# A change to a kernel

A Trainium2 kernel in raw Bass. Each change is traced through the code before it is run; then its result is given, and at the end why.

## The inputs

From the reference program:

~~~python
D_MODEL = 1024
BATCH = 1
SEQ = 512
DEPTH = 1
MEM_LEN = 256
MLA_HEADS = 8
MLA_Q_RANK = 384
MLA_KV_RANK = 256
MLA_NOPE = 64
MLA_ROPE = 32
MLA_V = 64
Q_BLOCK = 128
RET_HEADS = 4
RET_DK = 128
RET_DV = 128
RET_CHUNK = 128
MIX_WIDTH = MLA_HEADS * MLA_V + RET_HEADS * RET_DV
IN_WIDTHS = (MLA_Q_RANK, MLA_KV_RANK, MLA_ROPE,
             RET_HEADS * RET_DK, RET_HEADS * RET_DK, RET_HEADS * RET_DV, RET_HEADS * RET_DV)
IN_WIDTH = sum(IN_WIDTHS)
IN_SPLITS = tuple(int(s) for s in np.cumsum(IN_WIDTHS)[:-1])
X_HEADS = 4
X_HEAD_DIM = D_MODEL // X_HEADS
PEER_KEYS = 128
PEER_EXPERTS = PEER_KEYS * PEER_KEYS
PEER_HEADS = 8
PEER_TOPK = 16
PEER_DKEY = 256
PEER_BLOCK = 128
ROPE_BASE = 10000.0
EPS = 1e-6
NEG = -1e30
kernel_name = "hymba_mla_retention_peer_block"
_drawn_inputs = setup_inputs
def setup_inputs(seed: int = 0) -> dict:
    key = jax.random.key(seed)
    ks = jax.random.split(key, 24)
    f32 = jnp.float32
    def nrm(k, shape, scale):
        return jax.random.normal(k, shape, f32) * scale
    def gain(k, shape):
        return 1.0 + 0.02 * jax.random.normal(k, shape, f32)
    L = DEPTH
    return {
        "x": nrm(ks[0], (BATCH, SEQ, D_MODEL), 1.0),
        "mem": nrm(ks[1], (BATCH, MEM_LEN, D_MODEL), 1.0),
        "g_mix": gain(ks[2], (L, D_MODEL)),
        "w_in": nrm(ks[3], (L, D_MODEL, IN_WIDTH), D_MODEL ** -0.5),
        "g_q_lora": gain(ks[4], (L, MLA_Q_RANK)),
        "w_uq": nrm(ks[5], (L, MLA_Q_RANK, MLA_HEADS * (MLA_NOPE + MLA_ROPE)), MLA_Q_RANK ** -0.5),
        "g_kv_lora": gain(ks[6], (L, MLA_KV_RANK)),
        "w_ukv": nrm(ks[7], (L, MLA_KV_RANK, MLA_HEADS * (MLA_NOPE + MLA_V)), MLA_KV_RANK ** -0.5),
        "g_ret_gn": gain(ks[8], (L, RET_HEADS * RET_DV)),
        "w_o": nrm(ks[9], (L, MIX_WIDTH, D_MODEL), MIX_WIDTH ** -0.5),
        "g_xattn": gain(ks[10], (L, D_MODEL)),
        "g_mem": gain(ks[11], (L, D_MODEL)),
        "w_xq": nrm(ks[12], (L, D_MODEL, D_MODEL), D_MODEL ** -0.5),
        "w_xkv": nrm(ks[13], (L, D_MODEL, 2 * D_MODEL), D_MODEL ** -0.5),
        "w_xo": nrm(ks[14], (L, D_MODEL, D_MODEL), D_MODEL ** -0.5),
        "g_ffn": gain(ks[15], (L, D_MODEL)),
        "w_pq": nrm(ks[16], (L, D_MODEL, PEER_HEADS * PEER_DKEY), D_MODEL ** -0.5),
        "sub_keys": nrm(ks[17], (L, 2, PEER_KEYS, PEER_DKEY // 2), (PEER_DKEY // 2) ** -0.5),
        "u_experts": nrm(ks[18], (L, PEER_EXPERTS, D_MODEL), D_MODEL ** -0.5),
        "v_experts": nrm(ks[19], (L, PEER_EXPERTS, D_MODEL), PEER_HEADS ** -0.5),
        "g_final": gain(ks[20], (D_MODEL,)),
    }
def setup_inputs(seed=0):
    import zlib
    import numpy as np
    out = dict(_drawn_inputs(seed))
    spreads = {}
    factors = {'g_q_lora': 6.967,
     'g_kv_lora': 5.881,
     'g_ret_gn': 3.401,
     'g_xattn': 6.751,
     'g_mem': 5.644,
     'g_final': 8.702,
     'g_ffn': 8.0}
    for name, (base, spread) in spreads.items():
        noise = np.random.default_rng([zlib.crc32(name.encode()), seed]).standard_normal(out[name].shape)
        drawn = base * np.exp(spread * noise) if base else spread * noise
        out[name] = __import__('jax').numpy.asarray(drawn.astype(out[name].dtype))
    for name, factor in factors.items():
        out[name] = (out[name] * factor).astype(out[name].dtype)
    return out
~~~

## The kernel

This version passes the check below. Parts that the changes do not touch are left out, as marked.

~~~python
from contextlib import ExitStack
import numpy as np
import concourse.bass as bass
from concourse import mybir
P = 128
ALU = mybir.AluOpType
ACT = mybir.ActivationFunctionType
AX = mybir.AxisListType
F32 = mybir.dt.float32
U32 = mybir.dt.uint32
SEQ, D = 512, 1024
NBLK = SEQ // P
GROUPS = ((0,), (1,), (2, 3))
GMAX = max(len(g) for g in GROUPS)
DC = D // P
H, NOPE, ROPE, VD = 8, 64, 32, 64
QK = NOPE + ROPE
QR, KVR = 384, 256
RH, RD = 4, 128
MEM = 256
MT = MEM // P
XH, XD = 4, 256
PH, KEYS, TOPK = 8, 128, 16
CW = 256
W_SLOTS = 4
ROWS = 8
BANKS = 6
HEAD_STEPS = 2 * TOPK + 1
LAG = 2
EPS = 1e-6
NEG = -1e30
LOW = -3.0e38
MLA_SCALE = QK ** -0.5
X_SCALE = XD ** -0.5
CONST = {}
# ... lines 36 to 41 left out
CONST_W = _at
# ... lines 43 to 54 left out
    scale = RD ** -0.5
# ... lines 56 to 82 left out
    for g, blocks in enumerate(GROUPS):
# ... lines 84 to 88 left out
def nth(item, b, items):
    blocks = next(g for g in GROUPS if b in g)
    return items * blocks[0] + item * len(blocks) + b - blocks[0] + 1
def hooks(g):
    return len(GROUPS[g]) * (H + RH + XH + PH) + 8
def share(g, i, total):
    n = hooks(g)
    return range(i * total // n, (i + 1) * total // n)
class Signal:
    def __init__(self, sem):
        self.sem, self.n = sem, 0
class Tile:
    def __init__(self, ap, full, free, use):
        self.ap, self.full, self.free = ap, (full, use), (free, use)
def build_trunk(nc, t, out, consts):
    chunks = chunk_list()
    chunk_no = {key: n for n, key in enumerate(chunks)}
    norms = norm_list()
    norm_no = {key: n for n, key in enumerate(norms)}
    with ExitStack() as ctx:
        def sb(name, shape, dt=F32):
            return ctx.enter_context(nc.sbuf_tensor(name, shape, dt))
        def sem(name):
            return ctx.enter_context(nc.semaphore(name))
        banks = [ctx.enter_context(nc.psum_tensor(f"bank{k}", [P, 512], F32)) for k in range(8)]
        cst = sb("cst", [P, CONST_W])
        h_sb = sb("h_sb", [P, NBLK, D])
# ... lines 116 to 123 left out
        rows = sb("rows", [P, ROWS, D])
# ... lines 125 to 133 left out
        mem_t = rows[:, 2 + MT:4 + MT, :].rearrange("p a (c n) -> p (a c) n", n=MEM)
        stage_u = sb("stage_u", [P, TOPK], U32)
        stage_v = sb("stage_v", [P, TOPK], U32)
        dots = sb("dots", [P, TOPK])
        acts = sb("acts", [P, TOPK])
        pick_w = sb("pick_w", [P, TOPK])
        ssq = sb("ssq", [P, len(norms)])
# ... lines 141 to 156 left out
        def cut(*shape):
            n = int(np.prod(shape))
            ap = scratch[:, at[0]:at[0] + n]
            at[0] += n
            assert at[0] <= 5216
            names = "abc"[:len(shape)]
            if len(shape) == 1:
                return ap
            return ap.rearrange(f"p ({' '.join(names)}) -> p {' '.join(names)}",
                                **dict(zip(names, shape)))
# ... lines 167 to 181 left out
        ret_sig = cut(RD)
        at[0] = 0
        xq_t = cut(2, 2, GMAX * P)
        rest = cut(KEYS)
        cand = cut(TOPK, TOPK)
        cand2 = cut(TOPK * TOPK)
        hit = cut(TOPK, TOPK)
        hit2 = cut(TOPK, TOPK)
        key_s = cut(2, TOPK)
        best = cut(TOPK)
        soft = cut(TOPK)
        picked = cut(2, TOPK)
        small = cut(8)
        key_i = sb("key_i", [P, 2, TOPK], U32)
        best_c = sb("best_c", [P, TOPK], U32)
        split = sb("split", [P, 2, TOPK], U32)
        def const(name):
            a, b = CONST[name]
            return cst[:, a:b]
        ident = const("ident")
# ... lines 202 to 210 left out
        row_in = [sem(f"row_in{s}") for s in range(ROWS)]
# ... lines 212 to 215 left out
        dve_step = Signal(sem("dve_step"))
# ... lines 217 to 237 left out
        best_ready = Signal(sem("best_ready"))
        soft_ready = Signal(sem("soft_ready"))
        expert_ready = Signal(sem("expert_ready"))
        stage_step = sem("stage_step")
        row_used = sem("row_used")
        row_claimed = sem("row_claimed")
        gelu_ready = sem("gelu_ready")
        weights_ready = sem("weights_ready")
        t_ready = Signal(sem("t_ready"))
        out_ready = Signal(sem("out_ready"))
        tiles = {}
        uses = [0] * 8
        turn = [0, 0]
        chunk_freed = {}
        def tile(*name):
            return tiles[name]
        block = ctx.enter_context(nc.Block())
        @block.tensor
        def _(pe):
            def open_tile(name, long_lived=False):
                if long_lived:
                    k = BANKS + turn[1] % (8 - BANKS)
                    turn[1] += 1
                else:
                    k = turn[0] % BANKS
                    turn[0] += 1
                if uses[k]:
                    pe.wait_ge(bank_free[k], uses[k])
                uses[k] += 1
                tiles[name] = Tile(banks[k], bank_full[k], bank_free[k], uses[k])
                return tiles[name]
            def turn_over(tl, src, n, rows_out=P):
                for i in range(n):
                    ins = pe.transpose(tl.ap[0:rows_out, i * P:(i + 1) * P], src(i), ident)
                ins.then_inc(tl.full[0], 1)
# ... lines 273 to 277 left out
            def release(g, kind, n, tl):
                chunk_freed[(g, kind, n)] = tl.full
            def left_operand(kind, blocks, done, value):
                for j, b in enumerate(blocks):
                    pe.wait_ge(done.sem, value(b))
                    for i in range(2):
                        tl = open_tile((kind, b, i))
                        turn_over(tl, lambda c: mix[:, j, (4 * i + c) * P:(4 * i + c + 1) * P], 4)
            def rows_product(g, kind, n, width, blocks, tag, src):
                w = weights(g, kind, n)
                for j, b in enumerate(blocks):
                    if n == 0:
                        pe.wait_ge(*tile(src, b, 1).free)
                    tl = open_tile((tag, n, b))
                    for c in range(DC):
                        ins = pe.matmul(tl.ap[:, 0:width], a_t[:, c, j * P:(j + 1) * P], w[:, c, 0:width],
                                        start=c == 0, stop=c == DC - 1)
                    ins.then_inc(tl.full[0], 1)
                release(g, kind, n, tl)
# ... lines 297 to 332 left out
            for g, blocks in enumerate(GROUPS):
# ... lines 334 to 400 left out
                                ins.then_inc(to.full[0], 1)
                        if g == 0 and h < 2 * XH:
                            memory_product(h)
                items = [(h, b) for h in range(RH) for b in blocks]
                for n in range(len(items) + 2):
                    if n < len(items):
                        h, b = items[n]
# ... lines 408 to 443 left out
                        tl = open_tile(("r_s", h, b))
                        pe.matmul(tl.ap[:, 0:P], ret_qk_t[:, k, RD:2 * RD], ret_qk_t[:, k, 0:RD],
                                  start=True, stop=True).then_inc(tl.full[0], 1)
                left_operand("out_t", blocks, mixed, lambda b: b + 1)
                for c in range(4):
                    rows_product(g, "o", c, CW, blocks, "wo", "out_t")
                left_operand("x_t", blocks, normed, lambda b: norm_no[("x", b)] + 1)
                items = [(h, b) for h in range(XH) for b in blocks]
                for n in range(len(items) + LAG):
                    if n < len(items):
# ... lines 454 to 473 left out
                            ins = pe.matmul(tl.ap[:, 0:XD], probs_t[:, i % 2, m * P:(m + 1) * P],
                                            xv[:, m, h * XD:(h + 1) * XD], start=m == 0, stop=m == MT - 1)
                        ins.then_inc(tl.full[0], 1)
                left_operand("xo_t", blocks, x_out, lambda b: nth(XH - 1, b, XH))
                for c in range(4):
                    rows_product(g, "xo", c, CW, blocks, "wxo", "xo_t")
                left_operand("f_t", blocks, normed, lambda b: norm_no[("ffn", b)] + 1)
                for h in range(PH + 1):
                    if h < PH:
                        columns_product(g, "pq", h, blocks, ("pq", g), "f_t")
# ... lines 484 to 490 left out
                                                xq_t[:, (h - 1) % 2, i, j * P:(j + 1) * P], sk[:, i, :],
                                                start=True, stop=True)
                            ins.then_inc(tl.full[0], 1)
        @block.sync
        def _(sp):
            def rows_of(gain):
                return gain.rearrange("(a n) -> a n", a=1)
            sp.dma_start(h_sb[:, 0, :], t["x"][0, 0:P, :]).then_inc(x_in[0], 16)
            sp.dma_start(cst[:, :], consts).then_inc(const_in, 16)
            def gain(dst, src):
                sp.dma_start(dst, src.partition_broadcast(P)).then_inc(gains_in, 16)
            gain(g_mix[:, :], t["g_mix"][0])
            def load_chunk(no):
                g, kind, n = chunks[no]
                slot = no % W_SLOTS
                if no >= W_SLOTS:
                    sp.wait_ge(*chunk_freed[chunks[no - W_SLOTS]])
                dst = w_ring[:, slot, :].rearrange("p (c n) -> p c n", c=DC)
                if kind == "uq":
                    w = t["w_uq"][0].rearrange("(c p) n -> p c n", p=P)
                    dst = w_ring[:, slot, 0:3 * 384].rearrange("p (c n) -> p c n", c=3)
                    parts = [(dst[:, 0:1, :], w[:, 0:1, n * 384:(n + 1) * 384]),
                             (dst[:, 1:3, :], w[:, 1:3, n * 384:(n + 1) * 384])]
                elif kind == "ukv":
                    w = t["w_ukv"][0].rearrange("(c p) n -> p c n", p=P)
                    dst = w_ring[:, slot, :].rearrange("p (c n) -> p c n", c=2)
                    parts = [(dst[:, i, :], w[:, i, :]) for i in range(2)]
                elif kind in ("qk", "vg"):
                    w = t["w_in"][0].rearrange("(c p) n -> p c n", p=P)
                    first = QR + KVR + ROPE + (0 if kind == "qk" else 2 * RH * RD) + n * RD
                    parts = [(dst[:, :, i * RD:(i + 1) * RD],
                              w[:, :, first + i * RH * RD:first + i * RH * RD + RD]) for i in range(2)]
                else:
                    name, first, width = {
                        "in": ("w_in", n * CW, min(CW, QR + KVR + ROPE - n * CW)),
                        "o": ("w_o", n * CW, CW), "xk": ("w_xkv", n * CW, CW),
                        "xv": ("w_xkv", D + n * CW, CW), "xq": ("w_xq", n * CW, CW),
                        "xo": ("w_xo", n * CW, CW), "pq": ("w_pq", n * CW, CW)}[kind]
                    w = t[name][0].rearrange("(c p) n -> p c n", p=P)
                    parts = [(dst[:, i:i + 4, 0:width], w[:, i:i + 4, first:first + width]) for i in (0, 4)]
                for d, s in parts:
                    sp.dma_start(d, s).then_inc(w_in_slot[slot], 16)
            for no in range(W_SLOTS):
                load_chunk(no)
            for m in range(MT):
                sp.dma_start(mem_rows[:, m, :], t["mem"][0, m * P:(m + 1) * P, :]).then_inc(mem_in, 16)
            sp.dma_start(t_cur[:, :], t["g_mem"][0].partition_broadcast(P)).then_inc(g_mem_in, 16)
            sp.dma_start(rows[:, 1, 0:2 * P].rearrange("k (p d) -> k p d", p=2),
                         t["sub_keys"][0].rearrange("p k d -> k p d")).then_inc(sub_in, 16)
            gain(g_q[:, :], t["g_q_lora"][0])
            gain(g_kv[:, :], t["g_kv_lora"][0])
            gain(g_ret[:, :], t["g_ret_gn"][0])
            gain(g_x[:, :], t["g_xattn"][0])
            gain(g_ffn[:, :], t["g_ffn"][0])
            for b in range(1, NBLK):
                sp.dma_start(h_sb[:, b, :], t["x"][0, b * P:(b + 1) * P, :]).then_inc(x_in[b], 16)
            for no in range(W_SLOTS, len(chunks)):
                load_chunk(no)
            sp.wait_ge(normed.sem, norm_no[("mix", NBLK - 1)] + 1)
            sp.dma_start(g_mix[:, :], t["g_final"].partition_broadcast(P)).then_inc(g_fin_in, 16)
            for b in range(NBLK):
                sp.wait_ge(out_ready.sem, b + 1)
                sp.dma_start(out[0, b * P:(b + 1) * P, :], rows[:, b, :]).then_inc(out_done, 16)
            sp.wait_ge(out_done, 16 * NBLK)
        @block.scalar
        def _(act):
            def link(ins, sig=act_step):
                ins.then_inc(sig.sem, 1)
                sig.n += 1
                act.wait_ge(sig.sem, sig.n)
            def empty(tl, dst, src):
                nc.scalar.activation(dst, src, ACT.Copy).then_inc(tl.free[0], 1)
                act.wait_ge(*tl.free)
            def square_root(kind, b, src, junk):
                n = norm_no[(kind, b)]
                link(nc.scalar.activation(junk, src, ACT.Square, accum_out=ssq[:, n:n + 1]))
                link(nc.scalar.activation(std[:, n:n + 1], ssq[:, n:n + 1], ACT.Sqrt, bias=eps, scale=1.0 / D),
                     std_ready)
            def left_operand(kind, blocks):
                for j, b in enumerate(blocks):
                    for i in range(2):
                        tl = tile(kind, b, i)
                        act.wait_ge(*tl.full)
                        empty(tl, a_t[:, 4 * i:4 * i + 4, j * P:(j + 1) * P],
                              tl.ap[:, :].rearrange("p (c n) -> p c n", c=4))
            def gelu(n):
                act.wait_ge(row_used, ROWS + n * 2 * TOPK + TOPK)
                nc.scalar.activation(acts[:, :], dots[:, :], ACT.Gelu).then_inc(gelu_ready, 1)
                act.wait_ge(gelu_ready, n + 1)
            place = [0]
            def hook(g):
                if g == 0:
                    return
                blocks_before = GROUPS[g - 1]
                steps = share(g, place[0] % hooks(g), len(blocks_before) * PH * HEAD_STEPS)
                place[0] = place[0] + 1 if place[0] + 1 < hooks(g) else 0
                for step in steps:
                    if step % HEAD_STEPS == TOPK:
                        gelu(blocks_before[0] * PH + step // HEAD_STEPS)
            act.wait_ge(const_in, 16)
            for g, blocks in enumerate(GROUPS):
                nb = len(blocks)
# ... lines 593 to 680 left out
                for n in range(len(items) + 1):
                    if n < len(items):
# ... lines 683 to 689 left out
                        if n >= 1:
                            act.wait_ge(ret_gated.sem, nth(*items[n - 1], RH))
                        link(nc.scalar.activation(ret_e, ret_in[:, k, 3 * RD:], ACT.Exp, scale=-1.0), ret_exp)
                        hook(g)
                    if n >= 1:
                        h, b = items[n - 1]
                        k = (n - 1) % 3
# ... lines 697 to 700 left out
                        tl = tile("r_t", h, b)
                        act.wait_ge(*tl.full)
                        empty(tl, ret_qk_t[:, k, :], tl.ap[:, 0:2 * RD])
                for j, b in enumerate(blocks):
                    act.wait_ge(gn_var.sem, b + 1)
                    link(nc.scalar.activation(gn_s[:, 1, :], gn_s[:, 0, :], ACT.Sqrt, bias=eps), gn_std)
                left_operand("out_t", blocks)
# ... lines 708 to 754 left out
                            link(nc.scalar.activation(soft, best, ACT.Exp, bias=small[:, 0:1],
                                                      accum_out=small[:, 1:2]), soft_ready)
                            hook(g)
            with act.Fori(GROUPS[-1][0] * PH, NBLK * PH) as n:
                gelu(n)
            for b in range(NBLK):
                act.wait_ge(weights_ready, NBLK * PH)
                act.wait_ge(row_used, ROWS + 2 * TOPK * PH * NBLK)
                square_root("fin", b, h_sb[:, b, :], mix[:, 0, :])
        @block.vector
        def _(dve):
            def link(ins, sig=dve_step):
                ins.then_inc(sig.sem, 1)
                sig.n += 1
                dve.wait_ge(sig.sem, sig.n)
            def last_read(ins, tl):
                ins.then_inc(tl.free[0], 1)
                dve.wait_ge(*tl.free)
            def spread(ap, *shape):
                return ap.to_broadcast([P, *shape])
            def norm(kind, b, src, dst, gain):
                n = norm_no[(kind, b)]
                dve.wait_ge(std_ready.sem, n + 1)
                link(nc.vector.reciprocal(rstd[:, n:n + 1], std[:, n:n + 1]))
                nc.vector.scalar_tensor_tensor(dst, src, rstd[:, n:n + 1], gain, ALU.mult, ALU.mult)\
                    .then_inc(normed.sem, 1)
                dve.wait_ge(normed.sem, n + 1)
            def rotate(x, dst, cos, sin, n, half, sig):
                a = rot_a[:, 0:n * 2 * half].rearrange("p (n t f) -> p n t f", n=n, t=2)
                b = rot_b[:, 0:n * 2 * half].rearrange("p (n t f) -> p n t f", n=n, t=2)
                c4 = cos.unsqueeze(1).unsqueeze(1).to_broadcast([P, n, 2, half])
                s4 = sin.unsqueeze(1).unsqueeze(1).to_broadcast([P, n, 2, half])
                link(nc.vector.tensor_tensor(a, x, c4, ALU.mult))
                link(nc.vector.tensor_tensor(b, x, s4, ALU.mult))
                link(nc.vector.tensor_tensor(dst[:, :, 0, :], a[:, :, 0, :], b[:, :, 1, :], ALU.subtract))
                link(nc.vector.tensor_tensor(dst[:, :, 1, :], b[:, :, 0, :], a[:, :, 1, :], ALU.add), sig)
# ... lines 791 to 798 left out
                        sig.n += 1
                    hook(g)
            def expert_step(n, b, step):
                per_head = 16 * (2 * TOPK // ROWS)
                if step < TOPK:
                    k = step
                    s = k % ROWS
                    dve.wait_ge(row_in[s], n * per_head + 16 * (k // ROWS + 1))
                    nc.vector.tensor_tensor_reduce(out=rows[:, s, :], in0=rows[:, s, :], in1=t_cur[:, :], scale=1.0,
                                                   scalar=0.0, op0=ALU.mult, op1=ALU.add,
                                                   accum_out=dots[:, k:k + 1]).then_inc(row_used, 1)
                elif step == TOPK:
                    dve.wait_ge(gelu_ready, n + 1)
                    g_n = gate[:, n, :] if isinstance(n, int) else gate[:, bass.ds(n, 1), :].rearrange("p a k -> p (a k)")
                    nc.vector.tensor_tensor(pick_w[:, :], acts[:, :], g_n, ALU.mult).then_inc(weights_ready, 1)
                    dve.wait_ge(weights_ready, n + 1)
                else:
                    k = step - TOPK - 1
                    s = k % ROWS
                    dve.wait_ge(row_in[s], n * per_head + 16 * ((TOPK + k) // ROWS + 1))
                    nc.vector.scalar_tensor_tensor(h_sb[:, b, :], rows[:, s, :], pick_w[:, k:k + 1], h_sb[:, b, :],
                                                   ALU.mult, ALU.add).then_inc(row_used, 1)
                    dve.wait_ge(row_used, ROWS + n * (2 * TOPK) + TOPK + k + 1)
            place = [0]
            def hook(g):
                if g == 0:
                    return
                first = GROUPS[g - 1][0]
                steps = share(g, place[0], len(GROUPS[g - 1]) * PH * HEAD_STEPS)
                place[0] = place[0] + 1 if place[0] + 1 < hooks(g) else 0
                for step in steps:
                    n = first * PH + step // HEAD_STEPS
                    if step % (PH * HEAD_STEPS) == 0:
                        expert_tokens(n // PH)
                    expert_step(n, n // PH, step % HEAD_STEPS)
            def expert_tokens(b):
                n = norm_no[("ffn", b)]
                link(nc.vector.scalar_tensor_tensor(t_cur[:, :], h_sb[:, b, :], rstd[:, n:n + 1], g_ffn[:, :],
                                                    ALU.mult, ALU.mult), t_ready)
            def choose(h, b):
                tl = tile("ps", h, b)
                dve.wait_ge(*tl.full)
                for p in range(2):
                    s = tl.ap[:, p * KEYS:(p + 1) * KEYS]
                    link(nc.vector.max(key_s[:, p, 0:8], s))
                    link(nc.vector.match_replace(rest, key_s[:, p, 0:8], s, LOW))
                    link(nc.vector.max(key_s[:, p, 8:16], rest))
                    link(nc.vector.max_index(key_i[:, p, 8:16], key_s[:, p, 8:16], rest))
                    ins = nc.vector.max_index(key_i[:, p, 0:8], key_s[:, p, 0:8], s)
                    if p == 0:
                        link(ins)
                    else:
                        last_read(ins, tl)
                link(nc.vector.tensor_tensor(cand, key_s[:, 0, :].unsqueeze(2).to_broadcast([P, TOPK, TOPK]),
                                             key_s[:, 1, :].unsqueeze(1).to_broadcast([P, TOPK, TOPK]), ALU.add))
                pairs = cand.rearrange("p a b -> p (a b)")
                link(nc.vector.max(best[:, 0:8], pairs))
                link(nc.vector.match_replace(cand2, best[:, 0:8], pairs, LOW))
                link(nc.vector.max(best[:, 8:16], cand2))
                link(nc.vector.tensor_scalar(small[:, 0:1], best[:, 0:1], -1.0, None, ALU.mult), best_ready)
                link(nc.vector.max_index(best_c[:, 0:8], best[:, 0:8], pairs))
                link(nc.vector.max_index(best_c[:, 8:16], best[:, 8:16], cand2))
                link(nc.vector.tensor_scalar(split[:, 0, :], best_c[:, :], 4, None, ALU.logical_shift_right))
                link(nc.vector.tensor_scalar(split[:, 1, :], best_c[:, :], 15, None, ALU.bitwise_and))
                for p in range(2):
                    link(nc.vector.tensor_tensor(hit, split[:, p, :].unsqueeze(2).to_broadcast([P, TOPK, TOPK]),
                                                 const("iota").unsqueeze(1).to_broadcast([P, TOPK, TOPK]),
                                                 ALU.is_equal))
                    link(nc.vector.tensor_tensor(hit2, hit, key_i[:, p, :].unsqueeze(1).to_broadcast([P, TOPK, TOPK]),
                                                 ALU.mult))
                    link(nc.vector.tensor_reduce(picked[:, p, :], hit2, AX.X, ALU.add))
                dve.wait_ge(soft_ready.sem, nth(h, b, PH))
                link(nc.vector.reciprocal(small[:, 2:3], small[:, 1:2]))
                link(nc.vector.tensor_scalar(gate[:, b * PH + h, :], soft, small[:, 2:3], None, ALU.mult))
                link(nc.vector.scalar_tensor_tensor(expert[:, b * PH + h, :], picked[:, 0, :], float(KEYS),
                                                    picked[:, 1, :], ALU.mult, ALU.add), expert_ready)
            dve.sem_inc(row_used, ROWS)
            dve.wait_ge(const_in, 16)
            for g, blocks in enumerate(GROUPS):
                nb = len(blocks)
# ... lines 879 to 1013 left out
                        choose(h, b)
                        hook(g)
            for b in GROUPS[-1]:
                expert_tokens(b)
                with dve.Fori(b * PH, (b + 1) * PH) as n:
                    for step in range(HEAD_STEPS):
                        expert_step(n, b, step)
            dve.wait_ge(g_fin_in, 16)
            for b in range(NBLK):
                norm("fin", b, h_sb[:, b, :], rows[:, b, :], g_mix[:, :])
                dve.sem_inc(out_ready.sem, 1)
        @block.gpsimd
        def _(pool):
            def gathers(n):
                for kind, (stage, table) in enumerate(((stage_u, t["u_experts"]), (stage_v, t["v_experts"]))):
                    nc.gpsimd.tensor_copy(stage[:, :], expert[:, bass.ds(n, 1), :].rearrange("p a k -> p (a k)"))\
                        .then_inc(stage_step, 1)
                    pool.wait_ge(stage_step, 2 * n + kind + 1)
                    for k in range(TOPK):
                        s = k % ROWS
                        pool.wait_ge(row_used, n * 2 * TOPK + kind * TOPK + k + 1)
                        pool.sem_inc(row_claimed, 1)
                        nc.gpsimd.indirect_dma_start(
                            rows[:, s, :], None, table[0],
                            bass.IndirectOffsetOnAxis(ap=stage[:, k:k + 1], axis=0)).then_inc(row_in[s], 16)
            for blocks in GROUPS:
                for j, b in enumerate(blocks):
                    with pool.Fori(b * PH, (b + 1) * PH) as n:
                        pool.wait_ge(expert_ready.sem, (n - b * PH) * len(blocks) + (blocks[0] * PH + j + 1))
                        gathers(n)
def r_count(h, b):
    n = 0
    for blocks in GROUPS:
# ... lines 1047 to 1053 left out
_INS = ["x", "mem", "g_mix", "w_in", "g_q_lora", "w_uq", "g_kv_lora", "w_ukv", "g_ret_gn", "w_o", "g_xattn", "g_mem",
        "w_xq", "w_xkv", "w_xo", "g_ffn", "w_pq", "sub_keys", "u_experts", "v_experts", "g_final"]
def kernel(**inputs):
# ... lines 1057 to 1060 left out
    for name in _INS:
        a = np.ascontiguousarray(inputs[name])
        arrays[f"in_{name}"] = a
        t[name] = nc.dram_tensor(f"in_{name}", a.shape, mybir.dt.from_np(a.dtype), kind="ExternalInput").ap()
    arrays["in_consts"] = constants()
    consts = nc.dram_tensor("in_consts", (P, CONST_W), F32, kind="ExternalInput").ap()
    out = nc.dram_tensor("out_0", (1, SEQ, D), F32, kind="ExternalOutput").ap()
# ... lines 1068 to 1071 left out
~~~

## The check

Each version is built for the chip and then run in the instruction-level simulator with its race detector on. The run must end, and the outputs must be finite and agree with the reference within bounds. A version can fail by a data race, a semaphore race, a deadlock, NaN or inf, wrong values, a read of memory that it has not written, or a refusal by the build. The simulator fills memory that was never written with NaN and refuses most reads of bytes that still belong to an earlier tile.

## Change 1, to the kernel above

~~~diff
--- before.py
+++ after.py
@@ -24,8 +24,14 @@
 CW = 256
 W_SLOTS = 4
 ROWS = 8
-BANKS = 6
+BANKS = 5
+SUM_BANK = 6
 HEAD_STEPS = 2 * TOPK + 1
+DVE_ROWS = TOPK + TOPK // 2
+PE_ROWS = TOPK // 2
+DIAGS = 4
+PER_HEAD = 16 * (2 * TOPK // ROWS)
+EARLY = 4
 LAG = 2
 EPS = 1e-6
 NEG = -1e30
@@ -89,11 +95,34 @@
 def nth(item, b, items):
     blocks = next(g for g in GROUPS if b in g)
     return items * blocks[0] + item * len(blocks) + b - blocks[0] + 1
-def hooks(g):
-    return len(GROUPS[g]) * (H + RH + XH + PH) + 8
-def share(g, i, total):
-    n = hooks(g)
-    return range(i * total // n, (i + 1) * total // n)
+SHARES = {"mla": 1.0, "ret": 2.0, "add": 1.3, "x": 2.0, "choose": 2.0}
+def step_plan():
+    plan = {}
+    places = []
+    for g, blocks in enumerate(GROUPS):
+        nb = len(blocks)
+        kinds = (["mla"] * (H * nb) + ["ret"] * (RH * nb) + ["add"] * 4 + ["x"] * (XH * nb) + ["add"] * 4
+                 + ["choose"] * (PH * nb))
+        places.append([(g, i, SHARES[k] * (nb if k == "add" else 1)) for i, k in enumerate(kinds)])
+        for i in range(len(kinds)):
+            plan[(g, i)] = range(0)
+    for g, blocks in enumerate(GROUPS):
+        chosen = PH * len(blocks)
+        where = places[g][-chosen + len(blocks):]
+        heads = PH * len(blocks)
+        if g + 1 < len(GROUPS):
+            where = where + places[g + 1][:-PH * len(GROUPS[g + 1])]
+        else:
+            heads = EARLY
+        total = heads * HEAD_STEPS
+        first = blocks[0] * PH * HEAD_STEPS
+        whole, seen, done = sum(w for *_, w in where), 0.0, 0
+        for gg, i, w in where:
+            seen += w
+            upto = round(total * seen / whole)
+            plan[(gg, i)] = range(first + done, first + upto)
+            done = upto
+    return plan
 class Signal:
     def __init__(self, sem):
         self.sem, self.n = sem, 0
@@ -105,6 +134,8 @@
     chunk_no = {key: n for n, key in enumerate(chunks)}
     norms = norm_list()
     norm_no = {key: n for n, key in enumerate(norms)}
+    plan = step_plan()
+    loop_from = GROUPS[-1][0] * PH + EARLY
     with ExitStack() as ctx:
         def sb(name, shape, dt=F32):
             return ctx.enter_context(nc.sbuf_tensor(name, shape, dt))
@@ -134,6 +165,7 @@
         mem_t = rows[:, 2 + MT:4 + MT, :].rearrange("p a (c n) -> p (a c) n", n=MEM)
         stage_u = sb("stage_u", [P, TOPK], U32)
         stage_v = sb("stage_v", [P, TOPK], U32)
+        diag = sb("diag", [P, DIAGS, P])
         dots = sb("dots", [P, TOPK])
         acts = sb("acts", [P, TOPK])
         pick_w = sb("pick_w", [P, TOPK])
@@ -182,11 +214,11 @@
         ret_sig = cut(RD)
         at[0] = 0
         xq_t = cut(2, 2, GMAX * P)
-        rest = cut(KEYS)
+        rest = cut(2, KEYS)
         cand = cut(TOPK, TOPK)
         cand2 = cut(TOPK * TOPK)
-        hit = cut(TOPK, TOPK)
-        hit2 = cut(TOPK, TOPK)
+        hit = cut(2, TOPK, TOPK)
+        hit2 = cut(2, TOPK, TOPK)
         key_s = cut(2, TOPK)
         best = cut(TOPK)
         soft = cut(TOPK)
@@ -239,7 +271,10 @@
         soft_ready = Signal(sem("soft_ready"))
         expert_ready = Signal(sem("expert_ready"))
         stage_step = sem("stage_step")
-        row_used = sem("row_used")
+        dve_used = sem("dve_used")
+        pe_used = sem("pe_used")
+        diag_ready = sem("diag_ready")
+        sum_taken = Signal(sem("sum_taken"))
         row_claimed = sem("row_claimed")
         gelu_ready = sem("gelu_ready")
         weights_ready = sem("weights_ready")
@@ -247,7 +282,7 @@
         out_ready = Signal(sem("out_ready"))
         tiles = {}
         uses = [0] * 8
-        turn = [0, 0]
+        turn = [0]
         chunk_freed = {}
         def tile(*name):
             return tiles[name]
@@ -256,8 +291,7 @@
         def _(pe):
             def open_tile(name, long_lived=False):
                 if long_lived:
-                    k = BANKS + turn[1] % (8 - BANKS)
-                    turn[1] += 1
+                    k = BANKS
                 else:
                     k = turn[0] % BANKS
                     turn[0] += 1
@@ -266,6 +300,27 @@
                 uses[k] += 1
                 tiles[name] = Tile(banks[k], bank_full[k], bank_free[k], uses[k])
                 return tiles[name]
+            def expert_step(n, b, step, start=False, stop=False):
+                k = step - TOPK - 1
+                if k < 0 or k % 2 == 0:
+                    return
+                s = k % ROWS
+                pe.wait_ge(diag_ready, n * PE_ROWS + k // 2 + 1)
+                pe.wait_ge(row_in[s], n * PER_HEAD + 16 * ((TOPK + k) // ROWS + 1))
+                for i in range(2):
+                    ins = pe.matmul(banks[SUM_BANK + i][:, :], diag[:, k // 2 % DIAGS, :],
+                                    rows[:, s, i * 512:(i + 1) * 512], start=start, stop=stop)
+                ins.then_inc(pe_used, 1)
+            place = [0]
+            def hook(g):
+                for at_step in plan[(g, place[0])]:
+                    n, step = divmod(at_step, HEAD_STEPS)
+                    b, first_k, last_k = n // PH, TOPK + 2, 2 * TOPK
+                    start = n % PH == 0 and step == first_k
+                    if start and b:
+                        pe.wait_ge(sum_taken.sem, b)
+                    expert_step(n, b, step, start, n % PH == PH - 1 and step == last_k)
+                place[0] = place[0] + 1 if (g, place[0] + 1) in plan else 0
             def turn_over(tl, src, n, rows_out=P):
                 for i in range(n):
                     ins = pe.transpose(tl.ap[0:rows_out, i * P:(i + 1) * P], src(i), ident)
@@ -401,6 +456,8 @@
                                 ins.then_inc(to.full[0], 1)
                         if g == 0 and h < 2 * XH:
                             memory_product(h)
+                        if h < H:
+                            hook(g)
                 items = [(h, b) for h in range(RH) for b in blocks]
                 for n in range(len(items) + 2):
                     if n < len(items):
@@ -444,9 +501,12 @@
                         tl = open_tile(("r_s", h, b))
                         pe.matmul(tl.ap[:, 0:P], ret_qk_t[:, k, RD:2 * RD], ret_qk_t[:, k, 0:RD],
                                   start=True, stop=True).then_inc(tl.full[0], 1)
+                    if n < len(items):
+                        hook(g)
                 left_operand("out_t", blocks, mixed, lambda b: b + 1)
                 for c in range(4):
                     rows_product(g, "o", c, CW, blocks, "wo", "out_t")
+                    hook(g)
                 left_operand("x_t", blocks, normed, lambda b: norm_no[("x", b)] + 1)
                 items = [(h, b) for h in range(XH) for b in blocks]
                 for n in range(len(items) + LAG):
@@ -474,9 +534,12 @@
                             ins = pe.matmul(tl.ap[:, 0:XD], probs_t[:, i % 2, m * P:(m + 1) * P],
                                             xv[:, m, h * XD:(h + 1) * XD], start=m == 0, stop=m == MT - 1)
                         ins.then_inc(tl.full[0], 1)
+                    if n < len(items):
+                        hook(g)
                 left_operand("xo_t", blocks, x_out, lambda b: nth(XH - 1, b, XH))
                 for c in range(4):
                     rows_product(g, "xo", c, CW, blocks, "wxo", "xo_t")
+                    hook(g)
                 left_operand("f_t", blocks, normed, lambda b: norm_no[("ffn", b)] + 1)
                 for h in range(PH + 1):
                     if h < PH:
@@ -491,6 +554,20 @@
                                                 xq_t[:, (h - 1) % 2, i, j * P:(j + 1) * P], sk[:, i, :],
                                                 start=True, stop=True)
                             ins.then_inc(tl.full[0], 1)
+                            hook(g)
+            for b in GROUPS[-1]:
+                heads = range(max(loop_from, b * PH), (b + 1) * PH)
+                first, last = heads[0], heads[-1]
+                if first % PH == 0:
+                    pe.wait_ge(sum_taken.sem, b)
+                    for step in range(HEAD_STEPS):
+                        expert_step(first, b, step, start=step == TOPK + 2)
+                    first += 1
+                with pe.Fori(first, last) as n:
+                    for step in range(HEAD_STEPS):
+                        expert_step(n, b, step)
+                for step in range(HEAD_STEPS):
+                    expert_step(last, b, step, stop=step == 2 * TOPK)
         @block.sync
         def _(sp):
             def rows_of(gain):
@@ -573,20 +650,22 @@
                         act.wait_ge(*tl.full)
                         empty(tl, a_t[:, 4 * i:4 * i + 4, j * P:(j + 1) * P],
                               tl.ap[:, :].rearrange("p (c n) -> p c n", c=4))
-            def gelu(n):
-                act.wait_ge(row_used, ROWS + n * 2 * TOPK + TOPK)
-                nc.scalar.activation(acts[:, :], dots[:, :], ACT.Gelu).then_inc(gelu_ready, 1)
-                act.wait_ge(gelu_ready, n + 1)
+            def expert_step(n, step):
+                k = step - TOPK - 1
+                if step == TOPK:
+                    act.wait_ge(dve_used, DVE_ROWS + n * DVE_ROWS + TOPK)
+                    nc.scalar.activation(acts[:, :], dots[:, :], ACT.Gelu).then_inc(gelu_ready, 1)
+                    act.wait_ge(gelu_ready, n + 1)
+                    act.wait_ge(weights_ready, n + 1)
+                elif k >= 0 and k % 2 == 1:
+                    act.wait_ge(pe_used, PE_ROWS + n * PE_ROWS + k // 2 + 1 - DIAGS)
+                    nc.scalar.activation(diag[:, k // 2 % DIAGS, :], ident, ACT.Copy, scale=pick_w[:, k:k + 1])\
+                        .then_inc(diag_ready, 1)
             place = [0]
             def hook(g):
-                if g == 0:
-                    return
-                blocks_before = GROUPS[g - 1]
-                steps = share(g, place[0] % hooks(g), len(blocks_before) * PH * HEAD_STEPS)
-                place[0] = place[0] + 1 if place[0] + 1 < hooks(g) else 0
-                for step in steps:
-                    if step % HEAD_STEPS == TOPK:
-                        gelu(blocks_before[0] * PH + step // HEAD_STEPS)
+                for at_step in plan[(g, place[0])]:
+                    expert_step(*divmod(at_step, HEAD_STEPS))
+                place[0] = place[0] + 1 if (g, place[0] + 1) in plan else 0
             act.wait_ge(const_in, 16)
             for g, blocks in enumerate(GROUPS):
                 nb = len(blocks)
@@ -690,7 +769,6 @@
                         if n >= 1:
                             act.wait_ge(ret_gated.sem, nth(*items[n - 1], RH))
                         link(nc.scalar.activation(ret_e, ret_in[:, k, 3 * RD:], ACT.Exp, scale=-1.0), ret_exp)
-                        hook(g)
                     if n >= 1:
                         h, b = items[n - 1]
                         k = (n - 1) % 3
@@ -701,6 +779,8 @@
                         tl = tile("r_t", h, b)
                         act.wait_ge(*tl.full)
                         empty(tl, ret_qk_t[:, k, :], tl.ap[:, 0:2 * RD])
+                    if n < len(items):
+                        hook(g)
                 for j, b in enumerate(blocks):
                     act.wait_ge(gn_var.sem, b + 1)
                     link(nc.scalar.activation(gn_s[:, 1, :], gn_s[:, 0, :], ACT.Sqrt, bias=eps), gn_std)
@@ -755,18 +835,19 @@
                             link(nc.scalar.activation(soft, best, ACT.Exp, bias=small[:, 0:1],
                                                       accum_out=small[:, 1:2]), soft_ready)
                             hook(g)
-            with act.Fori(GROUPS[-1][0] * PH, NBLK * PH) as n:
-                gelu(n)
+            with act.Fori(loop_from, NBLK * PH) as n:
+                for step in range(HEAD_STEPS):
+                    expert_step(n, step)
             for b in range(NBLK):
-                act.wait_ge(weights_ready, NBLK * PH)
-                act.wait_ge(row_used, ROWS + 2 * TOPK * PH * NBLK)
+                act.wait_ge(sum_taken.sem, b + 1)
                 square_root("fin", b, h_sb[:, b, :], mix[:, 0, :])
         @block.vector
         def _(dve):
-            def link(ins, sig=dve_step):
+            def link(ins, sig=dve_step, hold=True):
                 ins.then_inc(sig.sem, 1)
                 sig.n += 1
-                dve.wait_ge(sig.sem, sig.n)
+                if hold:
+                    dve.wait_ge(sig.sem, sig.n)
             def last_read(ins, tl):
                 ins.then_inc(tl.free[0], 1)
                 dve.wait_ge(*tl.free)
@@ -784,7 +865,7 @@
                 b = rot_b[:, 0:n * 2 * half].rearrange("p (n t f) -> p n t f", n=n, t=2)
                 c4 = cos.unsqueeze(1).unsqueeze(1).to_broadcast([P, n, 2, half])
                 s4 = sin.unsqueeze(1).unsqueeze(1).to_broadcast([P, n, 2, half])
-                link(nc.vector.tensor_tensor(a, x, c4, ALU.mult))
+                link(nc.vector.tensor_tensor(a, x, c4, ALU.mult), hold=False)
                 link(nc.vector.tensor_tensor(b, x, s4, ALU.mult))
                 link(nc.vector.tensor_tensor(dst[:, :, 0, :], a[:, :, 0, :], b[:, :, 1, :], ALU.subtract))
                 link(nc.vector.tensor_tensor(dst[:, :, 1, :], b[:, :, 0, :], a[:, :, 1, :], ALU.add), sig)
@@ -799,80 +880,90 @@
                         sig.n += 1
                     hook(g)
             def expert_step(n, b, step):
-                per_head = 16 * (2 * TOPK // ROWS)
                 if step < TOPK:
                     k = step
                     s = k % ROWS
-                    dve.wait_ge(row_in[s], n * per_head + 16 * (k // ROWS + 1))
+                    dve.wait_ge(row_in[s], n * PER_HEAD + 16 * (k // ROWS + 1))
                     nc.vector.tensor_tensor_reduce(out=rows[:, s, :], in0=rows[:, s, :], in1=t_cur[:, :], scale=1.0,
                                                    scalar=0.0, op0=ALU.mult, op1=ALU.add,
-                                                   accum_out=dots[:, k:k + 1]).then_inc(row_used, 1)
+                                                   accum_out=dots[:, k:k + 1]).then_inc(dve_used, 1)
                 elif step == TOPK:
                     dve.wait_ge(gelu_ready, n + 1)
+                    dve.wait_ge(pe_used, PE_ROWS + n * PE_ROWS)
                     g_n = gate[:, n, :] if isinstance(n, int) else gate[:, bass.ds(n, 1), :].rearrange("p a k -> p (a k)")
                     nc.vector.tensor_tensor(pick_w[:, :], acts[:, :], g_n, ALU.mult).then_inc(weights_ready, 1)
                     dve.wait_ge(weights_ready, n + 1)
-                else:
+                elif (step - TOPK - 1) % 2 == 0:
                     k = step - TOPK - 1
                     s = k % ROWS
-                    dve.wait_ge(row_in[s], n * per_head + 16 * ((TOPK + k) // ROWS + 1))
+                    dve.wait_ge(row_in[s], n * PER_HEAD + 16 * ((TOPK + k) // ROWS + 1))
                     nc.vector.scalar_tensor_tensor(h_sb[:, b, :], rows[:, s, :], pick_w[:, k:k + 1], h_sb[:, b, :],
-                                                   ALU.mult, ALU.add).then_inc(row_used, 1)
-                    dve.wait_ge(row_used, ROWS + n * (2 * TOPK) + TOPK + k + 1)
+                                                   ALU.mult, ALU.add).then_inc(dve_used, 1)
+                    dve.wait_ge(dve_used, DVE_ROWS + n * DVE_ROWS + TOPK + k // 2 + 1)
             place = [0]
             def hook(g):
-                if g == 0:
-                    return
-                first = GROUPS[g - 1][0]
-                steps = share(g, place[0], len(GROUPS[g - 1]) * PH * HEAD_STEPS)
-                place[0] = place[0] + 1 if place[0] + 1 < hooks(g) else 0
-                for step in steps:
-                    n = first * PH + step // HEAD_STEPS
-                    if step % (PH * HEAD_STEPS) == 0:
+                for at_step in plan[(g, place[0])]:
+                    n, step = divmod(at_step, HEAD_STEPS)
+                    if step == 0 and n % PH == 0:
                         expert_tokens(n // PH)
-                    expert_step(n, n // PH, step % HEAD_STEPS)
+                    expert_step(n, n // PH, step)
+                place[0] = place[0] + 1 if (g, place[0] + 1) in plan else 0
+            def take_sum(b):
+                dve.wait_ge(pe_used, PE_ROWS + (b + 1) * PH * PE_ROWS)
+                for i in range(2):
+                    hb = h_sb[:, b, i * 512:(i + 1) * 512]
+                    link(nc.vector.tensor_tensor(hb, hb, banks[SUM_BANK + i][:, :], ALU.add),
+                         sum_taken if i else dve_step)
             def expert_tokens(b):
+                if b:
+                    take_sum(b - 1)
                 n = norm_no[("ffn", b)]
                 link(nc.vector.scalar_tensor_tensor(t_cur[:, :], h_sb[:, b, :], rstd[:, n:n + 1], g_ffn[:, :],
                                                     ALU.mult, ALU.mult), t_ready)
             def choose(h, b):
                 tl = tile("ps", h, b)
                 dve.wait_ge(*tl.full)
+                scores = [tl.ap[:, p * KEYS:(p + 1) * KEYS] for p in range(2)]
                 for p in range(2):
-                    s = tl.ap[:, p * KEYS:(p + 1) * KEYS]
-                    link(nc.vector.max(key_s[:, p, 0:8], s))
-                    link(nc.vector.match_replace(rest, key_s[:, p, 0:8], s, LOW))
-                    link(nc.vector.max(key_s[:, p, 8:16], rest))
-                    link(nc.vector.max_index(key_i[:, p, 8:16], key_s[:, p, 8:16], rest))
-                    ins = nc.vector.max_index(key_i[:, p, 0:8], key_s[:, p, 0:8], s)
-                    if p == 0:
-                        link(ins)
-                    else:
-                        last_read(ins, tl)
+                    link(nc.vector.max(key_s[:, p, 0:8], scores[p]), hold=p == 1)
+                for p in range(2):
+                    link(nc.vector.match_replace(rest[:, p, :], key_s[:, p, 0:8], scores[p], LOW), hold=p == 1)
+                for p in range(2):
+                    link(nc.vector.max(key_s[:, p, 8:16], rest[:, p, :]), hold=p == 1)
+                for p in range(2):
+                    link(nc.vector.max_index(key_i[:, p, 8:16], key_s[:, p, 8:16], rest[:, p, :]), hold=False)
+                link(nc.vector.max_index(key_i[:, 0, 0:8], key_s[:, 0, 0:8], scores[0]), hold=False)
+                last_read(nc.vector.max_index(key_i[:, 1, 0:8], key_s[:, 1, 0:8], scores[1]), tl)
                 link(nc.vector.tensor_tensor(cand, key_s[:, 0, :].unsqueeze(2).to_broadcast([P, TOPK, TOPK]),
                                              key_s[:, 1, :].unsqueeze(1).to_broadcast([P, TOPK, TOPK]), ALU.add))
                 pairs = cand.rearrange("p a b -> p (a b)")
                 link(nc.vector.max(best[:, 0:8], pairs))
                 link(nc.vector.match_replace(cand2, best[:, 0:8], pairs, LOW))
                 link(nc.vector.max(best[:, 8:16], cand2))
-                link(nc.vector.tensor_scalar(small[:, 0:1], best[:, 0:1], -1.0, None, ALU.mult), best_ready)
-                link(nc.vector.max_index(best_c[:, 0:8], best[:, 0:8], pairs))
+                link(nc.vector.tensor_scalar(small[:, 0:1], best[:, 0:1], -1.0, None, ALU.mult), best_ready,
+                     hold=False)
+                link(nc.vector.max_index(best_c[:, 0:8], best[:, 0:8], pairs), hold=False)
                 link(nc.vector.max_index(best_c[:, 8:16], best[:, 8:16], cand2))
-                link(nc.vector.tensor_scalar(split[:, 0, :], best_c[:, :], 4, None, ALU.logical_shift_right))
+                link(nc.vector.tensor_scalar(split[:, 0, :], best_c[:, :], 4, None, ALU.logical_shift_right),
+                     hold=False)
                 link(nc.vector.tensor_scalar(split[:, 1, :], best_c[:, :], 15, None, ALU.bitwise_and))
                 for p in range(2):
-                    link(nc.vector.tensor_tensor(hit, split[:, p, :].unsqueeze(2).to_broadcast([P, TOPK, TOPK]),
+                    link(nc.vector.tensor_tensor(hit[:, p, :, :],
+                                                 split[:, p, :].unsqueeze(2).to_broadcast([P, TOPK, TOPK]),
                                                  const("iota").unsqueeze(1).to_broadcast([P, TOPK, TOPK]),
-                                                 ALU.is_equal))
-                    link(nc.vector.tensor_tensor(hit2, hit, key_i[:, p, :].unsqueeze(1).to_broadcast([P, TOPK, TOPK]),
-                                                 ALU.mult))
-                    link(nc.vector.tensor_reduce(picked[:, p, :], hit2, AX.X, ALU.add))
+                                                 ALU.is_equal), hold=p == 1)
+                for p in range(2):
+                    link(nc.vector.tensor_tensor(hit2[:, p, :, :], hit[:, p, :, :],
+                                                 key_i[:, p, :].unsqueeze(1).to_broadcast([P, TOPK, TOPK]),
+                                                 ALU.mult), hold=p == 1)
+                link(nc.vector.tensor_reduce(picked, hit2, AX.X, ALU.add))
                 dve.wait_ge(soft_ready.sem, nth(h, b, PH))
                 link(nc.vector.reciprocal(small[:, 2:3], small[:, 1:2]))
                 link(nc.vector.tensor_scalar(gate[:, b * PH + h, :], soft, small[:, 2:3], None, ALU.mult))
                 link(nc.vector.scalar_tensor_tensor(expert[:, b * PH + h, :], picked[:, 0, :], float(KEYS),
                                                     picked[:, 1, :], ALU.mult, ALU.add), expert_ready)
-            dve.sem_inc(row_used, ROWS)
+            dve.sem_inc(dve_used, DVE_ROWS)
+            dve.sem_inc(pe_used, PE_ROWS)
             dve.wait_ge(const_in, 16)
             for g, blocks in enumerate(GROUPS):
                 nb = len(blocks)
@@ -1014,10 +1105,12 @@
                         choose(h, b)
                         hook(g)
             for b in GROUPS[-1]:
-                expert_tokens(b)
-                with dve.Fori(b * PH, (b + 1) * PH) as n:
+                if b * PH >= loop_from:
+                    expert_tokens(b)
+                with dve.Fori(max(loop_from, b * PH), (b + 1) * PH) as n:
                     for step in range(HEAD_STEPS):
                         expert_step(n, b, step)
+            take_sum(NBLK - 1)
             dve.wait_ge(g_fin_in, 16)
             for b in range(NBLK):
                 norm("fin", b, h_sb[:, b, :], rows[:, b, :], g_mix[:, :])
@@ -1031,7 +1124,17 @@
                     pool.wait_ge(stage_step, 2 * n + kind + 1)
                     for k in range(TOPK):
                         s = k % ROWS
-                        pool.wait_ge(row_used, n * 2 * TOPK + kind * TOPK + k + 1)
+                        if kind == 0 and k < ROWS:
+                            if k % 2 == 0:
+                                pool.wait_ge(dve_used, n * DVE_ROWS + TOPK + (TOPK - ROWS + k) // 2 + 1)
+                            else:
+                                pool.wait_ge(pe_used, n * PE_ROWS + (TOPK - ROWS + k) // 2 + 1)
+                        elif kind == 0 or k < ROWS:
+                            pool.wait_ge(dve_used, (n + 1) * DVE_ROWS + (k - ROWS if kind == 0 else k + ROWS) + 1)
+                        elif k % 2 == 0:
+                            pool.wait_ge(dve_used, (n + 1) * DVE_ROWS + TOPK + (k - ROWS) // 2 + 1)
+                        else:
+                            pool.wait_ge(pe_used, (n + 1) * PE_ROWS + (k - ROWS) // 2 + 1)
                         pool.sem_inc(row_claimed, 1)
                         nc.gpsimd.indirect_dma_start(
                             rows[:, s, :], None, table[0],
~~~

### Trace

1. Hunks in order.
   - Constants: `BANKS = 5`, `SUM_BANK = 6`, `DVE_ROWS` = 24, `PE_ROWS` = 8, `DIAGS` = 4, `PER_HEAD` = 64, `EARLY` = 4.
   - `step_plan()` replaces `hooks` and `share`; `loop_from` = 20.
   - New `diag` [128, 4, 128]; `rest`, `hit` and `hit2` gain a leading 2.
   - `row_used` becomes `dve_used` and `pe_used`; `diag_ready` and `sum_taken` are new.
   - Long-lived tiles use bank 5 only, short ones banks 0..4.
   - PE gains `expert_step`, hooks and a tail loop.
   - ACT makes the diagonals; its retention hook moves below the `r_t` empty; the final wait changes.
   - DVE takes even v rows, adds `take_sum`, and drops holds in `rotate` and `choose`.
   - Pool's wait splits by slot owner.

2. Does the plan cover every step once, and only after its head is chosen? Group 0 has 7 choose places (weight 14) plus group 1's places before choosing: 8 + 8 + 5.2 + 8 + 5.2 = 34.4. Its 264 steps advance about 10.9 per choose place, so head 1 (step 33) starts near choose place 4, and it was chosen at place 1. Group 2 spreads 132 steps over 14 places; step 99 (head 3 of block 2) falls at index 10, choose place 12, while that head is chosen at place 6. The last `upto` equals `total`. Group 1 runs through group 2's pre-choose places, where group 2's own steps follow. Heads 16..19 are planned and loops begin at 20.

3. Can Pool overwrite a row still in use? DVE's base for head n is 24 + 24n and PE's is 8 + 8n, after the two `sem_inc`s.
   - Head n, u row k = 0: previous user is v row 8 of head n-1, threshold 24n + 16 + 4 + 1, the fifth even row.
   - k = 7: v row 15, `pe_used` 8n + 8, the eighth odd row.
   - u row 8: 24(n+1) + 1, the first dot. v row 0: 24(n+1) + 9, the ninth dot.
   - v row 9: `pe_used` 8(n+1) + 1, v row 1.
   
   For n = 0 the odd thresholds 5..8 are met by the initial 8. Every slot matches its last reader.

4. Do two engines incrementing `pe_used` make a semaphore race? PE's first increment follows `pe.wait_ge(diag_ready, ...)`; the first diagonal follows ACT's wait on 8 + 0 + 0 + 1 - 4 = 5, which only DVE's 8 can meet. So DVE's addition is ordered before any PE increment, and values above 8 come from PE alone. Waits on `row_in[s]` are safe too: a slot's next gather is issued only after the previous use, so two gathers never share that count in flight.

5. `diag`, `pick_w`, `acts`, `dots`. For k = 9 (index 4, slot 0) ACT waits 8 + 8n + 1, meaning PE finished index 0 of that slot. Index 0 of head n waits 8n + 5, which is index 4 of head n-1, the same slot. `pick_w` is rewritten after `dve.wait_ge(pe_used, PE_ROWS + n * PE_ROWS)`, so all eight PE rows of head n-1, and thus the ACT reads that fed them, are done. ACT reads `pick_w` only after `act.wait_ge(weights_ready, n + 1)`. `dots` is guarded by DVE's `gelu_ready` wait, `acts` by DVE's own step 16 preceding the next dots.

6. Is the PE sum legal and correct? The product is diag transposed times a [128, 512] row: 512 fp32, one whole bank. Banks 6 and 7 are out of `open_tile`'s reach (0..4 and 5). Per the Trainium skill's PSUM page, a first matmul clears written bits over its own bank, so interleaved transposes elsewhere leave these sums alone. `start` falls at step 18 of each block's head 0 on both halves. Off-diagonal zeros meet fully gathered, finite rows.

7. Bank handover. `take_sum(b)` waits 8 + 64(b+1), all PE rows of the block; it reads each bank with one PSUM operand. PE's next start waits `sum_taken` ≥ b, incremented on the second half after the first was held. Tail: block 2 runs PE heads 20..22 in the loop, then 23; block 3 waits 3, runs 24 with start, 25..30, then 31. DVE calls `expert_tokens(3)`, hence `take_sum(2)`, giving 3; then `take_sum(3)` gives 4 for ACT's last `b + 1`. No same-bank collision is left.

8. Do the dropped holds expose a stale read? The skill's Vector page says a same-engine read-after-write needs a semaphore. `match_replace` reads both `key_s` halves after the p = 1 hold, whose count includes p = 0; the same holds for `rest`, `hit` and `hit2`. Three of the four `key_i` writes are without a hold (`last_read` waits for the fourth), but the `cand` link waits a `dve_step` total that includes those increments, well before `hit2`. `rotate` waits both products. `small[:, 0:1]` reaches ACT through `best_ready`. The reduction of [128, 2, 16, 16] gives `picked` [128, 2, 16].

9. Is PSUM freed early in `choose`? The free rides the last `max_index`; the preceding one reads the same tile. The skill describes VectorE as strict FIFO, so the last completion follows the earlier reader.

10. Space: the choose cuts total 1024 + 256 + 256 + 256 + 512 + 512 + 104 = 2920, under 5216. `diag` adds 2 KiB per partition; the full total cannot be formed.

11. Is the final phase ordered without the old `row_used` wait? ACT reads `h_sb[:, b, :]` after `sum_taken` ≥ b + 1, behind all DVE updates of that block. DVE writes `rows[:, 0..3]` after `take_sum(3)`, when PE's reads are all done.

12. Can the new PE hooks deadlock? At choose, PE issues `ps(h, b)` and then hooks; DVE hooks after `choose(h, b)`, ACT after its exp. All three follow the same place, and each waits only on that place or an earlier one. In retention, ACT's hook sits after the `r_t` empty of item n-1, which PE issues before hook n. In the add phases PE hooks after each product. What ACT and DVE await before their hooks in the mla and x loops is left out, as are the long-lived users now confined to bank 5. A cycle there can be neither shown nor excluded.

13. The ACT copy with `scale=pick_w[:, k:k + 1]` is a [128, 1] pointer scale, which the Trainium skill's ScalarE page allows; `ident` is loaded before `const_in` passes.

14. Weighing: no printed line shows a race, wrong value or illegal operand. The riskiest new access is PE's read of `rows` against the next gather, closed by `pool.wait_ge(pe_used, ...)`. The residual risk is a deadlock through left-out loop order or the single long-lived bank. The forecast is a pass.

Verdict before the run: it passes the check (chance of passing: 69 in 100).

### Result

The version passed the check.

## Why change 1 passed

A near version deadlocked:

~~~text
DeadlockException: Deadlock detected!
simulate(): machine quiescent with 8 timeline(s) still parked — deadlock:
  Core 0: PE waits for ACT, ACT waits for PE.
  The program has branches, so an instruction said to be still to come may never run.
  Core 0: PE is stuck at I-1370 (EventSemaphore, just before kernel.py:502): bank_free3 (Sem134) is 34 and must be >= 35. ACT I-4853 (Activation, kernel.py:639) would add 1, but comes 3 instructions after I-4848, where ACT is stuck; 52 more instructions would add to it.
[cut]
~~~

From that version to this one:

~~~diff
--- before.py
+++ after.py
@@ -770,5 +770,4 @@
                             act.wait_ge(ret_gated.sem, nth(*items[n - 1], RH))
                         link(nc.scalar.activation(ret_e, ret_in[:, k, 3 * RD:], ACT.Exp, scale=-1.0), ret_exp)
-                        hook(g)
                     if n >= 1:
                         h, b = items[n - 1]
@@ -781,4 +780,6 @@
                         act.wait_ge(*tl.full)
                         empty(tl, ret_qk_t[:, k, :], tl.ap[:, 0:2 * RD])
+                    if n < len(items):
+                        hook(g)
                 for j, b in enumerate(blocks):
                     act.wait_ge(gn_var.sem, b + 1)
~~~

The place most easily broken was the position of ACT's hook in the retention loop, because the PE now takes part in the expert steps too. ACT's `expert_step` can wait on `pe_used`, and through `weights_ready` on DVE, which itself waits on `pe_used`. PE's hook stands at the end of its iteration, after the products that need free banks. In the passing version ACT first runs `empty(tl, ret_qk_t[:, k, :], tl.ap[:, 0:2 * RD])` for item n-1 and only then, under `if n < len(items):`, calls `hook(g)`. So ACT has freed that bank before it can depend on PE's hook of the same iteration.

In the near version `hook(g)` followed the `ret_exp` link, ahead of that `empty`. The message shows the cycle: PE is stuck because `bank_free3` is 34 and must be >= 35; the ACT activation I-4853 that would add 1 comes 3 instructions after I-4848, where ACT is stuck. The message says ACT waits for PE; the exact semaphore is cut, so `pe_used` is likely. The moved call is the only difference between the two.

The deciding rule comes from the code and the message: a queue's instructions issue in order, so a release placed behind a wait for something that its own waiter issues only after waiting for that release never comes.

On a chip. No chip run of this version is shown, and a pass in the simulator leaves that open.

The trace in hindsight. Step 12 decided it: "ACT's hook sits after the `r_t` empty of item n-1, which PE issues before hook n" is the line that separates the two versions. It rested partly on left-out retention lines, and it left the mla and x loops and the single long-lived bank open; the pass settles these for the simulator.

Step 2's closing claim that group 1 runs through group 2's "pre-choose places, where group 2's own steps follow" holds, though it does not say that group 2's steps begin two choose places later, since `len(blocks)` = 2 places are left out; 16 - 2 = 14 agrees with its own count. The remaining counts, 10.9 per place, 2920 and the row thresholds, recount correctly.

To carry over. When an engine gains waits inside a loop it shares with others, check on every other engine that the releases this engine needs for the same iteration are issued before the call that can wait on it.
